# A change to a kernel

A Trainium2 kernel in raw Bass. Each change is traced through the code before it is run; then its result is given, and at the end why.

## The inputs

From the reference program:

~~~python
D_MODEL = 1024
BATCH = 1
SEQ = 512
DEPTH = 2
GRID_W = 64
CTX_LEN = 256
MLA_HEADS = 8
MLA_Q_LORA = 256
MLA_KV_LORA = 128
MLA_NOPE = 64
MLA_ROPE = 32
MLA_V = 64
ROPE_BASE = 10000.0
ATTN_QUERY_BLOCK = 128
FNET_GROUPS = 4
FNET_GROUP_DIM = 128
FNET_WIDTH = FNET_GROUPS * FNET_GROUP_DIM
NAT_HEADS = 8
NAT_HEAD_DIM = 64
NAT_WIDTH = NAT_HEADS * NAT_HEAD_DIM
NAT_WIN_H = 8
NAT_WIN_W = 16
N_BRANCHES = 3
IN_SIZES = (MLA_Q_LORA, MLA_KV_LORA, MLA_ROPE, FNET_WIDTH, NAT_WIDTH, NAT_WIDTH, NAT_WIDTH, N_BRANCHES * D_MODEL)
IN_DIM = sum(IN_SIZES)
N_GROUPS = 4
EXPERTS_PER_GROUP = 8
N_EXPERTS = N_GROUPS * EXPERTS_PER_GROUP
TOP_K = 2
D_EXPERT = 512
MOE_BLOCK = 128
LN_EPS = 1e-6
kernel_name = 'hybrid_mla_fnet_natten_hmoe_dit'
~~~

The reference program's inputs, by name, type and shape:

~~~text
x: float32 [1, 512, 1024]
c: float32 [1, 1024]
ctx: float32 [1, 256, 1024]
c_ctx: float32 [1024]
w_ada: float32 [2, 1024, 6144]
b_ada: float32 [2, 6144]
w_in: float32 [2, 1024, 5536]
b_in: float32 [2, 5536]
q_norm_g: float32 [2, 256]
kv_norm_g: float32 [2, 128]
w_uq: float32 [2, 256, 768]
w_uk: float32 [2, 128, 512]
w_uv: float32 [2, 128, 512]
rpb: float32 [2, 8, 15, 31]
w_o_mla: float32 [2, 512, 1024]
w_o_fnet: float32 [2, 512, 1024]
w_o_nat: float32 [2, 512, 1024]
w_out: float32 [2, 1024, 1024]
b_out: float32 [2, 1024]
ln1_g: float32 [2, 1024]
ln1_b: float32 [2, 1024]
w_rg: float32 [2, 1024, 4]
b_rg: float32 [2, 4]
w_re: float32 [2, 1024, 32]
b_re: float32 [2, 32]
w_gate_e: float32 [2, 32, 1024, 512]
w_up_e: float32 [2, 32, 1024, 512]
w_down_e: float32 [2, 32, 512, 1024]
ln2_g: float32 [2, 1024]
ln2_b: float32 [2, 1024]
~~~

## The kernel

This version passes the check below. Parts that the changes do not touch are left out, as marked.

~~~python
from contextlib import ExitStack
import numpy as np
import concourse.bass as bass
from concourse import mybir
F32 = mybir.dt.float32
I32 = mybir.dt.int32
F32R = mybir.dt.float32r
ALU = mybir.AluOpType
ACT = mybir.ActivationFunctionType
AX_X = mybir.AxisListType.X
P = 128
D = 1024
DEPTH = 2
SEQ, CTX = 512, 256
TOK = SEQ + CTX
NTILES = TOK // P
CTX_TILES = CTX // P
KD = D // P
GRID_W = 64
ROWS = SEQ // GRID_W
Q_LORA, KV_LORA, ROPE, NOPE, VDIM, HEADS = 256, 128, 32, 64, 64, 8
QK = NOPE + ROPE
# ... lines 23 to 25 left out
BCOL = 8
PAIRS = HEADS // 2
# ... lines 28 to 34 left out
MAXB = TOK // P
NX = (2 * TOK) // (P + 1)
# ... lines 37 to 44 left out
MLA_SCALE = float(QK ** -0.5)
NAT_SCALE = float(64 ** -0.5)
NEG = -1.0e30
BLOCKS = [(CTX, SEQ), (0, CTX)]
# ... lines 49 to 53 left out
C_IOTA = C_TOKF + NTILES
C_COS = C_IOTA + P
C_SIN = C_COS + TOK
C_END = C_SIN + TOK
NCONST = 4
def latent_order():
    n = np.arange(SEQ)
    b, r, j = n // (ROWS * BCOL), n // BCOL % ROWS, n % BCOL
    return r * GRID_W + b * BCOL + j
def shape_constants():
    c = np.zeros((P, C_END), np.float32)
    i = np.arange(P)
    c[:, C_ID:C_ID + P] = np.eye(P)
    c[:, C_TRI:C_TRI + P] = i[:, None] < i[None, :]
    c[:, C_ONE:C_ONE + P] = 1.0
    ang = 2 * np.pi * np.outer(i, i) / GDIM
    c[:, C_CSD:C_CSD + GDIM] = np.cos(ang) / np.sqrt(GDIM)
    c[:, C_CSD + GDIM:C_CSD + 2 * GDIM] = np.sin(ang) / np.sqrt(GDIM)
    c[:, C_I4:C_I4 + NG] = np.arange(NG)
    c[:, C_I32:C_I32 + NE] = np.arange(NE)
    c[:, C_EBASE:C_EBASE + NE] = np.arange(NE) * P
    c[:, C_BLK:C_BLK + MAXB - 1] = P * np.arange(1, MAXB)
    c[:, C_J:C_J + NX] = np.arange(NX)
    c[:NE, C_TOP:C_TOP + NE] = np.arange(NE)[:, None] <= np.arange(NE)[None, :]
    c[:NE, C_TOP + NE:C_TOP + 2 * NE] = np.arange(NE)[:, None] < np.arange(NE)[None, :]
    c[:, C_NH:C_NH + 8] = -0.5
    c[:, C_PICK], c[:, C_PICK + 3] = 1.0, 1.0
    c[:, C_TOKF:C_TOKF + NTILES] = np.arange(NTILES)[None, :] * P + i[:, None]
    c[:, C_IOTA:C_IOTA + P] = np.arange(P)
    c[:QK, C_COS:C_COS + TOK] = 1.0
    t = latent_order()
    inv = np.power(np.float32(10000.0), -np.arange(8, dtype=np.float32) / 8)
    for half, pos in enumerate((t // GRID_W, t % GRID_W)):
        a = inv[:, None] * pos[None, :].astype(np.float32)
# ... lines 88 to 94 stand in the diff
        a = 2 * np.pi * (np.outer(k, k) % n) / n
        m = np.stack([np.cos(a), -np.sin(a)]) / np.sqrt(n)
        dft.append(m.reshape(2, n // P, P, n).transpose(2, 0, 1, 3).reshape(P, -1))
    tok = (np.arange(NTILES)[None, :] * P + i[:, None]).astype(np.int32)
    return c, np.concatenate(dft, 1).astype(np.float32), tok, np.zeros((P, SLOTS // P), np.int32)
def program(nc, a, out):
    cst_d, dft_d, tok_d, zero_d = a["cst"], a["dft"], a["tok"], a["zeros"]
    h_d = nc.dram_tensor("h_rows", [TOK, D], F32, kind="Internal").ap()
# ... lines 103 to 105 left out
    rpb_d = nc.dram_tensor("rpb_rows", [HEADS * 15, BCOL, RP], F32, kind="Internal").ap()
    rep_d = nc.dram_tensor("rpb_rep", [HEADS, ROWS, ROWS, BCOL * (RP - 1)], F32, kind="Internal").ap()
    with ExitStack() as ctx:
# ... lines 109 to 114 left out
        A = sb("arena", [P, 167 * KB])
        def ar(kb, n, off=0):
            o = int(kb * KB) + off
            return A[:, o:o + n]
        def ar3(kb, x, y):
            return ar(kb, x * y).rearrange("p (a b) -> p a b", a=x)
        cst = sb("cst", [P, C_END])
        ident = cst[:, C_ID:C_ID + P]
        ones = cst[:, C_ONE:C_ONE + P]
        tri = cst[:, C_TRI:C_TRI + P]
        x_sb = sb("x_sb", [P, NTILES, D])
        krb = sb("krb", [P, 2])
# ... lines 127 to 129 left out
        csT = sb("csT", [P, KD, 2])
        crow = sb("crow", [P, KD, 2])
# ... lines 132 to 156 left out
        W = [ar3(0, KD, 512), ar3(16, KD, 512)]
        hT = ar3(32, KD, TOK)
        ofT = ar3(56, 4, TOK)
        nqT, nkT, nv = ar3(68, 4, TOK), ar3(80, 4, TOK), ar3(92, NTILES, 512)
        cnT = ar3(104, 3, TOK)
        v = ar3(113, NTILES, 512)
        fT = ar3(125, 4, TOK)
        dft = ar(137, 5120)
        XD = ar3(68, NTILES, 1024)
        ucq = ar3(125, NTILES, 384)
        sq = ar(144.5, 384)
        z2 = [ar(157, D), ar(161, D)]
        brq = ar(141, 896)
        mod_sb = ar(80, MOD_FIRST * 512)
        ada = [ar3(kb, 2, 512) for kb in (104, 113, 117, 121)]
        ada_row, mod_stage = ar(108, 512), ar(165, 512)
        mod_acc = [ar3(157, 2, 512), ar3(161, 2, 512)]
        bin_rows, rpb_z, mod_rows = ar(110, P), ar(110.5, P), ar(111, P)
        zeros = ar(165, 512)
# ... lines 176 to 188 stand in the diff
        PRn = [ar(12, 1024), ar(16, 1024)]
        PTn = [[ar3(kb, 4, P) for kb in two] for two in ((20, 22), (24, 110))]
        def by_rows(w):
            return w.rearrange("p (b r j) -> p r b j", r=ROWS, j=BCOL)
        hT_hi, hT_los = rd3(32, KD, TOK), [rd3(125, KD // 2, TOK), rd3(155, KD // 2, TOK)]
        hT_tmp = [rd3(149, 1, TOK), rd3(152, 1, TOK)]
        graw = [ar3(4 * r, KD, P) for r in range(GRAW)]
        ghi, glo = [rd3(16, KD, P), rd3(20, KD, P)], [rd3(24, KD, P), rd3(28, KD, P)]
        def hT_lo(k):
            return hT_los[k // 4][:, k % 4, :]
        oT_mla, oT_nat = ar3(113, 4, TOK), ar3(92, 4, TOK)
        mT = ar3(68, KD, TOK)
        WO = [ar3(104, 4, 512), ar3(137, 4, 512)]
        sg = [ar(145, 512), ar(147, 512)]
        rows = {n: ar(92 + 4 * k, D) for k, n in enumerate(
            ["ln_g", "ln_b", "bout", "ga0", "ga1", "sc0", "sc1", "sh0", "sh1"])}
        tt8, h8, hTt = [ar(32, D), ar(36, D), ar(158, D)], [ar(40, D), ar(44, D)], [ar3(136, KD, P), ar3(140, KD, P)]
        place = [ar3(80 + 3 * k, NTILES, P) for k in range(2)]
        named = [ar3(86 + k, NTILES, NE) for k in range(2)]
        wr = ar3(128, KD, 36)
        brow = ar(128, 36, 288)
        lg = ar(128, 216, 324).rearrange("p (a b) -> p a b", a=NTILES)
        rt = ar(128, 480, 540).rearrange("p (a b) -> p a b", a=NTILES)
        oh = ar(128, 384, 1020).rearrange("p (k a b) -> p k a b", k=2, a=NTILES)
        em = ar(128, 192, 1404).rearrange("p (a b) -> p a b", a=NTILES)
        raw = [ar3(8 * r, 4, 512) for r in range(RAW)]
        whi = [rd3(48 + 16 * r, 4, 512) for r in range(RING)]
        wlo = [rd3(56 + 16 * r, 4, 512) for r in range(RING)]
        xb = [ar(112, D), ar(116, D)]
        xTh = [rd3(120, KD, P), rd3(124, KD, P)]
        xTl = [rd3(128, KD, P), rd3(132, KD, P)]
        aTh = [rd3(136, 4, P), rd3(138, 4, P)]
        aTl = [rd3(140, 4, P), rd3(142, 4, P)]
        sgm = ar(144, FE)
        am = [ar(146, FE), ar(148, FE)]
        yb = [ar(150, D), ar(154, D)]
        wg, wu, wd = ar3(32, KD, FE), ar3(48, KD, FE), ar3(64, 4, D)
        xbT, aT = ar3(104, KD, P), ar3(108, 4, P)
        rows2 = {n: ar(120 + 4 * k, D) for k, n in enumerate(["ln_g", "ln_b", "gf0", "gf1"])}
        yg = [[ar(32, D), ar(36, D)], [ar(40, D), ar(44, D)]]
        t12 = [ar(48, D), ar(52, D)]
# ... lines 230 to 233 left out
        vec_taken = sem("vec_taken")
        act_taken = sem("act_taken")
        slot_taken_v = sem("slot_taken_v")
        chain = sem("dve_chain")
# ... lines 238 to 241 left out
        ada_in, dft_in, mla_in = sem("ada_in"), sem("dft_in"), sem("mla_in")
# ... lines 243 to 313 left out
        def schedule(L):
            items = [(h, t) for h in range(HEADS) for t in qtiles(L)]
            per, steps = len(qtiles(L)), [("head", 0)]
            for i in range(len(items) + 2):
# ... lines 318 to 323 left out
                if i % per == 1 and i // per + 1 < HEADS:
                    steps.append(("head", i // per + 1))
            return steps
        ITEMS = [HEADS * len(qtiles(L)) for L in range(DEPTH)]
# ... lines 328 to 344 left out
            own = [(L, j) for j in range(MOD_FIRST, MOD_CHUNKS)]
            nxt = [(L + 1, j) for j in range(MOD_FIRST) if L + 1 < DEPTH]
            return own + nxt
        def hook_of(L, n):
            return n + 2 if L == 0 else 2 * n + 2
        def MJ(L):
            return sum(len(mod_jobs(k)) for k in range(L))
        def GS(L):
# ... lines 353 to 359 stand in the diff
        mark = {}
        gate_act = []
        gate_vec = []
        CB = [MOD_FIRST + 7 * L for L in range(DEPTH)]
        gate_used = []
        @block.tensor
        def _(pe):
            st = {"g": 0, "chunk": 0, "s": 0}
            def vec(nv_min=0):
                n = len(vgroups)
                if n >= 2:
                    pe.wait_ge(vec_taken, n - 1)
                return vbank[n % 2]
# ... lines 373 to 377 left out
            def close(ins, lst):
                ins.then_inc(groups_done, 1)
                st["g"] += 1
                lst.append(st["g"])
# ... lines 382 to 390 left out
            def modulation(L):
                pe.wait_ge(ada_in, 48 + 16 * L)
                ps = vec()
                last = pe.transpose(ps[:, 0:40], bin_rows[0:40, :], ident[0:40, 0:40])
                close(last, vgroups)
                if L == 0:
                    pe.wait_ge(cond_ready, 1)
                    for j in range(MOD_FIRST):
                        w = chunk()
                        ps = vec()
                        for k in range(KD):
                            last = pe.matmul(ps[0:2, :], csT[:, k, :], w[:, k, :], start=(k == 0), stop=(k == KD - 1))
                        close(last, vgroups)
                        chunk_end()
                pe.wait_ge(mod_back, 32 * (L + 1))
                ps = vec()
                close(pe.transpose(ps[:, 0:32], mod_rows[0:32, :], ident[0:32, 0:32]), vgroups)
            def hook(L):
                h, st["hook"] = st["hook"], st["hook"] + 1
                for n in range(len(mod_jobs(L))):
                    if hook_of(L, n) == h:
                        pe.wait_ge(acc_step, 16 * (MJ(L) + n + 1))
                        ps = vec()
                        for v_ in range(2):
                            last = pe.matmul(ps[0:2, :], cst[:, C_PICK + 2 * v_:C_PICK + 2 * v_ + 2],
                                             mod_acc[n % 2][:, v_, :], start=(v_ == 0), stop=(v_ == 1))
                        close(last, vgroups)
            pe.wait_ge(consts_in, 16 * NCONST)
            modulation(0)
            for L in range(DEPTH):
                qt, qb = qtiles(L), qblocks(L)
                barrier("pe", pe)
                for n, t in enumerate(range(NTILES)):
                    pe.wait_ge(z_ready, ZB(L, "h1") + n + 1)
                    for half in range(2):
# ... lines 426 to 429 left out
                        close(last, agroups)
# ... lines 431 to 433 left out
                for c, (name, blocks) in enumerate((("f", qb), ("nq", qb), ("nk", BLOCKS))):
                    w = chunk()
                    for m in range(4):
                        for o, nn in blocks:
                            ps = act()
                            for k in range(KD):
                                last = pe.matmul(ps[:, 0:nn], w[:, k, m * P:(m + 1) * P], hT[:, k, o:o + nn],
                                                 start=(k == 0), stop=(k == KD - 1))
                            close(last, agroups)
                        hook(L)
                    chunk_end()
                    if name == "f":
                        pe.wait_ge(act_taken, len(agroups))
                        for t in qt:
                            for half in range(2):
                                ps = act()
                                for q in range(2):
                                    g = 2 * half + q
                                    last = pe.matmul(ps[:, q * 256:(q + 1) * 256], fT[:, g, t * P:(t + 1) * P],
                                                     cst[:, C_CSD:C_CSD + 256], start=True, stop=True)
                                close(last, agroups)
# ... lines 455 to 457 left out
                        for g in range(GROUPS):
                            for o, nn in qb:
# ... lines 460 to 468 left out
                                close(last, agroups)
                                mark["dft_done", L] = st["g"]
                            hook(L)
                w = chunk()
                for t in range(NTILES):
                    ps = vec()
                    for k in range(KD):
                        last = pe.matmul(ps[:, 0:384], hT[:, k, t * P:(t + 1) * P], w[:, k, 0:384],
                                         start=(k == 0), stop=(k == KD - 1))
# ... lines 478 to 489 stand in the diff
                    ps = vec()
                    for k in range(KD):
                        last = pe.matmul(ps[:, 0:512], hT[:, k, t * P:(t + 1) * P], w[:, k, :],
                                         start=(k == 0), stop=(k == KD - 1))
                    close(last, vgroups)
                chunk_end()
                for t in range(NTILES):
# ... lines 497 to 500 left out
                    close(last, agroups)
                pe.wait_ge(act_taken, len(agroups))
                pe.wait_ge(mla_in, 16 * NMLA * (L + 1))
                for t in range(NTILES):
                    ps = vec()
                    last = pe.matmul(ps[:, 0:512], cnT[:, 2, t * P:(t + 1) * P], wuv[:, :], start=True, stop=True)
                    close(last, vgroups)
                barrier("pe", pe)
                def finish_heads(src, count):
                    pe.wait_ge(vec_taken, count)
                    for t in qt:
# ... lines 512 to 514 left out
                        close(last, agroups)
                def latent_attention():
                    ib = IB[L]
                    heads = {}
                    turned = {}
                    pe.wait_ge(perm_ready, 2 * L + 2)
                    for step in schedule(L):
                        kind = step[0]
# ... lines 523 to 534 stand in the diff
                                                 cnT[:, 2, o:o + nn], start=True, stop=True)
                                close(last, agroups)
                            heads[h] = (len(vgroups), len(agroups))
                        if kind == "score":
                            _, i, h, t = step
                            nk = TOK if t >= CTX_TILES else CTX
                            pe.wait_ge(vec_taken, heads[h][0])
                            pe.wait_ge(act_taken, heads[h][1])
# ... lines 543 to 545 left out
                            for o, nn in ((0, min(nk, 512)), (512, nk - 512)):
                                if nn > 0:
                                    last = pe.matmul(s[:, o:o + nn], qT[h % 2][0:QK, t * P:(t + 1) * P],
                                                     kT[h % 2][0:QK, o:o + nn], start=True, stop=True)
                            close(last, sgroups)
                        if kind == "turn":
# ... lines 552 to 554 left out
                            ps = vec()
                            for q in range(2):
                                last = pe.transpose(ps[:, q * P:(q + 1) * P], pr[:, q * P:(q + 1) * P], ident)
                            close(last, vgroups)
                            if t >= CTX_TILES:
# ... lines 560 to 563 left out
                                close(last, agroups)
                            turned[i] = (len(vgroups), len(agroups))
                        if kind == "value":
                            _, i, h, t = step
                            pe.wait_ge(vec_taken, turned[i][0])
                            pe.wait_ge(act_taken, turned[i][1])
                            kt = NTILES if t >= CTX_TILES else CTX_TILES
                            ps = vec()
# ... lines 572 to 574 left out
                            close(last, vgroups)
                    finish_heads(o_mla, len(vgroups))
                def grid_attention():
                    nib = NIB(L)
                    turned = {}
                    for step in nat_schedule(L):
# ... lines 581 to 583 left out
                        if kind == "score":
# ... lines 585 to 590 left out
                            elif edge:
                                parts = [(0, 0, 4), (4, CTX + 384, 2), (6, CTX, 2)]
                            else:
                                parts = [(0, CTX + P * lt, 4), (4, 0, 4)]
# ... lines 595 to 602 left out
                            close(last, sgroups)
                        if kind == "turn":
                            for e in range(2):
                                pe.wait_ge(nat_probs, 2 * (nib + i) + e + 1)
                                ps = act() if e else vec()
# ... lines 608 to 610 left out
                                close(last, agroups if e else vgroups)
                            turned[i] = (len(vgroups), len(agroups))
                        if kind == "value":
                            pe.wait_ge(vec_taken, turned[i][0])
# ... lines 615 to 619 left out
                            ps = vec()
# ... lines 621 to 626 left out
                            close(last, vgroups)
                    finish_heads(o_nat, len(vgroups))
# ... lines 629 to 668 left out
                def router(n):
                    pe.wait_ge(rows8_in, 16 * NROWS8 * (L + 1))
# ... lines 671 to 727 left out
                pe.wait_ge(vec_taken, len(vgroups))
# ... lines 729 to 732 left out
                pe.wait_ge(vec_taken, len(vgroups))
# ... lines 734 to 838 left out
        def _(dve):
            st = {"v": 0, "s": 0, "c": 0}
            def link(ins):
                st["c"] += 1
                ins.then_inc(chain, 1)
                dve.wait_ge(chain, st["c"])
            def take():
                n = st["v"]
                dve.wait_ge(groups_done, vgroups[n])
                st["v"] += 1
                return vbank[n % 2]
# ... lines 850 to 858 left out
            def mod_begin(L):
                ps = take()
                dve.tensor_copy(bT[:, :], ps[:, 0:40]).then_inc(vec_taken, 1)
            def mod_chunk(j):
                ps = take()
                cols = slice(j * 512, (j + 1) * 512)
                one = 1.0 if j // 2 == 1 else 0.0
                link(dve.tensor_scalar(mod_sb[0:2, cols], mod_sb[0:2, cols], one, None, ALU.add))
                last = dve.tensor_tensor(mod_sb[0:2, cols], ps[0:2, :], mod_sb[0:2, cols], ALU.add)
                link(last)
                dve.sem_inc(vec_taken, 1)
            def mod_end(L):
                dve.wait_ge(rpb_in, 32 * (L + 1))
                dve.tensor_scalar(rpb_z[0:HEADS * 15, 0:RP], rpb_z[0:HEADS * 15, 0:RP], 1.0 / NAT_SCALE, None,
                                  ALU.mult).then_inc(bias_ready, 1)
                ps = take()
                dve.tensor_copy(modT[:, :, :].rearrange("p v j -> p (v j)"), ps[:, 0:32]).then_inc(vec_taken, 1)
            def mod_form(L, n):
                at = 16 * (MJ(L) + n)
                for i in range(16):
# ... lines 879 to 886 left out
                    dve.scalar_tensor_tensor(acc, ada[q][:, k % 2, :], csT[:, k, v_:v_ + 1],
                                             ada_row if i < 2 else acc, ALU.mult, ALU.add).then_inc(acc_step, 1)
            def mod_take(L, n):
                part = mod_jobs(L)[n][1] // 2
                ps = take()
                if MJ(L) + n:
                    dve.wait_ge(mod_out, 16 * (MJ(L) + n))
                dve.tensor_scalar(mod_stage[0:2, :], ps[0:2, :], 1.0 if part in (1, 4) else 0.0, None, ALU.add
                                  ).then_inc(vec_taken, 1)
# ... lines 896 to 906 left out
            for L in range(DEPTH):
# ... lines 908 to 925 left out
                    if n < jobs:
                        mod_form(L, n)
                dve.wait_ge(mla_in, 16 * NMLA * (L + 1))
                dve.wait_ge(groups_done, mark["dft_done", L])
                for t in range(NTILES):
                    ps = take()
                    dve.tensor_tensor(ucq[:, t, :], ps[:, 0:384], brq[:, 0:384], ALU.add
                                      ).then_inc(vec_taken, 1)
# ... lines 934 to 944 stand in the diff
                        last = dve.tensor_tensor(kT[b][64:96, o:o + nn], kpa[64:96, 0:nn], kpb[64:96, 0:nn], ALU.add)
                    link(last)
                for t in range(NTILES):
                    ps = take()
                    dve.tensor_tensor(nv[:, t, :], ps[:, 0:512], brq[:, 384:896], ALU.add).then_inc(vec_taken, 1)
                dve.wait_ge(vec_taken, st["v"])
                for t in range(NTILES):
                    link(dve.tensor_tensor(sq, ucq[:, t, :], ucq[:, t, :], ALU.mult))
                    dve.tensor_reduce(mv2[:, t, 0:1], sq[:, 0:256], AX_X, ALU.add)
                    link(dve.tensor_reduce(mv2[:, t, 1:2], sq[:, 256:384], AX_X, ALU.add))
                    link(dve.tensor_scalar(mv[:, t, 0:1], mv2[:, t, 0:1], 1.0 / Q_LORA, EPS, ALU.mult, ALU.add))
                    dve.tensor_scalar(mv[:, t, 1:2], mv2[:, t, 1:2], 1.0 / KV_LORA, EPS, ALU.mult, ALU.add
# ... lines 957 to 962 left out
                for t in range(NTILES):
                    ps = take()
                    dve.tensor_copy(v[:, t, :], ps[:, 0:512]).then_inc(vec_taken, 1)
                barrier("dve", dve)
                def latent_attention():
                    ib = IB[L]
                    for step in schedule(L):
                        kind = step[0]
                        if kind == "head":
                            h = step[1]
# ... lines 973 to 986 stand in the diff
                            s = take_slot((ib + i) % 2)
                            k = i % 4
                            link(dve.tensor_reduce(mxs[:, k:k + 1], s[:, 0:nk], AX_X, ALU.max))
                            dve.tensor_scalar(nmx[:, k:k + 1], mxs[:, k:k + 1], -MLA_SCALE, None, ALU.mult
                                              ).then_inc(nmax_ready, 1)
                        if kind == "turn":
                            _, i, h, t = step
                            ps = take()
                            dve.tensor_copy(PT[i % 2][:, 0:2, :].rearrange("p a b -> p (a b)"), ps[:, 0:256]
                                            ).then_inc(vec_taken, 1)
                            dve.wait_ge(probs_ready, ib + i + 1)
                            link(dve.reciprocal(rinv[:, i % 4:i % 4 + 1], rsum[:, i % 4:i % 4 + 1]))
                        if kind == "value":
                            _, i, h, t = step
                            ps = take()
                            dve.tensor_scalar(o_mla[:, t, h * 64:(h + 1) * 64], ps[:, 0:64],
                                              rinv[:, i % 4:i % 4 + 1], None, ALU.mult).then_inc(vec_taken, 1)
                def split_lower(c):
                    dve.wait_ge(hT_split[0], KD * L + c + 1)
                    dve.tensor_tensor(hT_lo(c), hT[:, c, :], hT_tmp[c % 2][:, 0, :].bitcast(F32),
                                      ALU.subtract).then_inc(hT_split[1], 1)
                def grid_attention():
                    nib = NIB(L)
                    for step in nat_schedule(L):
                        kind, i, hp, t = step
                        lt = t - CTX_TILES
                        if kind == "score":
# ... lines 1014 to 1016 left out
                            for e in range(2):
# ... lines 1018 to 1021 left out
                                add = bias[hp % 2][:, ROWS * e:ROWS * e + ROWS, o:o + BCOL * n]
                                dve.tensor_tensor_reduce(w, w, add, -NAT_SCALE, -NEG, ALU.add, ALU.min,
# ... lines 1024 to 1026 left out
                        if kind == "turn":
                            ps = take()
                            n = 4 if lt >= 0 else 2
                            dve.tensor_copy(PTn[i % 2][0][:, 0:n, :].rearrange("p a b -> p (a b)"), ps[:, 0:n * P]
                                            ).then_inc(vec_taken, 1)
# ... lines 1032 to 1034 left out
                        if kind == "value":
                            ps = take()
# ... lines 1037 to 1040 left out
                            last.then_inc(vec_taken, 1)
# ... lines 1042 to 1051 left out
                for jc in range(2):
                    for b in range(3):
                        for m in range(4):
                            if n // len(qb) + 1 < SLICES:
                                gate_lower(n // len(qb) + 1)
                            for o, nn in qb:
                                ps = take()
                                dve.wait_ge(act_taken, gate_act[GS(L) + n])
                                if b == 0:
                                    dve.tensor_tensor(mT[:, 4 * jc + m, o:o + nn], ps[:, 0:nn], sg[n % 2][:, 0:nn],
                                                      ALU.mult).then_inc(vec_taken, 1)
                                else:
                                    dve.tensor_tensor(sg[n % 2][:, 0:nn], ps[:, 0:nn], sg[n % 2][:, 0:nn],
                                                      ALU.mult).then_inc(vec_taken, 1)
                                n += 1
                barrier("dve", dve)
                dve.wait_ge(rows8_in, 16 * NROWS8 * (L + 1))
                nq = len(qt)
                def logits(n):
                    ps = take()
                    dve.tensor_tensor(lg[:, n, :], ps[:, 0:36], brow[:, :], ALU.add).then_inc(vec_taken, 1)
                def residual(n):
# ... lines 1074 to 1079 left out
                    dve.tensor_tensor(T, s[:, :], rows["bout"], ALU.add).then_inc(slot_taken_v, 1)
                    dve.wait_ge(slot_taken_v, before(L) + n + 1)
                    link(dve.tensor_tensor(T, T, rows[f"ga{c}"], ALU.mult))
                    link(dve.scalar_tensor_tensor(T, x_sb[:, t, :], ALPHA, T, ALU.mult, ALU.add))
                    moments(T, t, mv).then_inc(stats_ready, 1)
                residual(0)
                for n, t in enumerate(qt):
# ... lines 1087 to 1091 left out
                    link(dve.tensor_tensor(x_sb[:, t, :], T, rows["ln_b"], ALU.add))
# ... lines 1093 to 1097 left out
                dve.wait_ge(vec_taken, st["v"])
# ... lines 1099 to 1129 left out
                dve.tensor_tensor(em[:, 0:nq, :], oh[:, 0, 0:nq, :], oh[:, 1, 0:nq, :], ALU.add).then_inc(route_v, 1)
# ... lines 1131 to 1154 left out
                dve.tensor_scalar(xe[0:NE, 4 + NX:4 + NX + P], ones[0:NE, :], xe[0:NE, 0:1], None, ALU.mult
                                  ).then_inc(vec_taken, 1)
                ps = take()
                dve.tensor_copy(ids[:, :], ps[:, 0:NE]).then_inc(vec_taken, 1)
# ... lines 1159 to 1164 left out
                dve.tensor_scalar(xe[0:NE, 4:4 + NX], cst[0:NE, C_J:C_J + NX], xe[0:NE, 3:4], None, ALU.is_ge
                                  ).then_inc(vec_taken, 1)
# ... lines 1167 to 1178 left out
                dve.tensor_copy(ctl[0:1, 0:NX + 1], ps[0:1, 0:NX + 1]).then_inc(vec_taken, 1)
# ... lines 1180 to 1252 left out
                def merge(n):
# ... lines 1254 to 1260 left out
                    dve.scalar_tensor_tensor(T, Y[1], wtok[:, n, 1:2], T, ALU.mult, ALU.add).then_inc(t_ready, 1)
# ... lines 1262 to 1266 left out
                for n, t in enumerate(qt):
# ... lines 1268 to 1272 left out
                    dve.tensor_tensor(x_sb[:, t, :], T, rows2["ln_b"], ALU.add).then_inc(x_ready, 1)
# ... lines 1274 to 1278 left out
        def _(act):
            st = {"a": 0, "i": 0}
            def take():
                n = st["a"]
                act.wait_ge(groups_done, agroups[n])
                st["a"] += 1
                return abank[n % 2]
            act.wait_ge(consts_in, 16 * NCONST)
            act.activation(csT[:, :, :], crow[:, :, :], ACT.Sigmoid).then_inc(sig_ready, 1)
            for L in range(DEPTH):
# ... lines 1289 to 1320 left out
                act.wait_ge(mla_in, 16 * NMLA * (L + 1))
# ... lines 1322 to 1328 left out
                def latent_attention():
                    ib = IB[L]
                    for step in schedule(L):
                        kind = step[0]
                        if kind == "head":
                            h = step[1]
                            for o, nn in BLOCKS:
                                ps = take()
                                act.copy(kT[h % 2][0:NOPE, o:o + nn], ps[0:NOPE, 0:nn]).then_inc(act_taken, 1)
# ... lines 1338 to 1354 left out
                def split_first(c):
                    act.copy(hT_tmp[c % 2][:, 0, :], hT[:, c, :]).then_inc(hT_split[0], 1)
                def split_upper(c):
                    act.wait_ge(hT_split[1], KD * L + c + 1)
# ... lines 1359 to 1536 left out
        def _(pool):
            st = {"r": 0, "p": 0, "sum": 0}
            nh = cst[:, C_NH:C_NH + 2]
            def link(ins):
                st["p"] += 1
                ins.then_inc(pchain, 1)
                pool.wait_ge(pchain, st["p"])
            def deviation(var, dst):
                pool.wait_ge(stats_ready, st["r"] + 1)
                tmp = ptmp[:, st["r"] % NTILES:st["r"] % NTILES + 1]
                link(pool.tensor_scalar(tmp, var, EPS, None, ALU.add))
                pool.tensor_tensor(dst, tmp, nh[:, 0:1], ALU.pow).then_inc(rstd_ready, 1)
                st["r"] += 1
            def deviation_and_shift(mean_var, dst, shift):
                pool.wait_ge(stats_ready, st["r"] + 1)
                link(pool.tensor_scalar(ptmp[:, 0:1], mean_var[:, 1:2], EPS, None, ALU.add))
# ... lines 1553 to 1558 left out
            for L in range(DEPTH):
# ... lines 1560 to 1576 left out
                def mod_store(n):
                    of, j = jobs[n]
                    pool.wait_ge(vec_taken, mark["mod_taken", L, n])
# ... lines 1580 to 1583 left out
                    deviation(mv[:, t, 1:2], rstd[:, t:t + 1])
                for n in range(1, len(jobs) + 2):
                    if n < len(jobs):
                        mod_load(n)
                    if n >= 2:
                        mod_store(n - 2)
                pool.wait_ge(mod_out, 16 * MJ(L + 1))
                n = CB[L] + 3
# ... lines 1592 to 1614 stand in the diff
                    if b == 1:
                        barrier("pool", pool)
                    w = bias[b]
                    pool.memset(w[:, :, 32:64], 0.0)
                    pool.memset(w[:, :, 64:96], NEG).then_inc(nat_fill, 1)
                barrier("pool", pool)
                n = 0
                for jc in range(2):
                    for b in range(3):
                        for m in range(4):
                            for o, nn in qb:
                                if b > 0:
                                    pool.wait_ge(vec_taken, gate_vec[GS(L) + n])
# ... lines 1628 to 1630 left out
                                    pool.tensor_tensor(dst, dst, sg[n % 2][:, 0:nn], ALU.add).then_inc(pool_sum, 1)
# ... lines 1632 to 1635 left out
                for n, t in enumerate(qt):
# ... lines 1637 to 1646 left out
                    pool.tensor_tensor(h8[n % 2], h8[n % 2], rows[f"sh{c}"], ALU.add).then_inc(hrow_ready, 1)
# ... lines 1648 to 1655 left out
                pool.wait_ge(vec_taken, mark["ids", L])
# ... lines 1657 to 1701 left out
        def _(sp):
# ... lines 1703 to 1714 left out
            sp.dma_start(cst[:, :], cst_d).then_inc(consts_in, 16)
# ... lines 1716 to 1719 left out
            def mod_loads(L):
# ... lines 1721 to 1727 left out
                with nc.allow_non_contiguous_dma("two copies of the position table"):
                    table = a["rpb"][L].rearrange("h r c -> (h r) c")
                    sp.dma_start(rpb_z[0:HEADS * 15, 15:31], table[:, 7:23]).then_inc(rpb_in, 16)
                    sp.dma_start(rpb_z[0:HEADS * 15, 47:78], table).then_inc(rpb_in, 16)
# ... lines 1732 to 1759 left out
            for L in range(DEPTH):
# ... lines 1761 to 1768 left out
                sp.dma_start(rpb_d, rpb_z[0:HEADS * 15, 0:RP].unsqueeze(1).to_broadcast([HEADS * 15, BCOL, RP])
                             ).then_inc(rows_out, 16)
                sp.wait_ge(rows_out, 16 * (L + 1))
                for r in range(ROWS):
                    sp.dma_start(rep_d[:, :, r, :], bass.AP(
                        rpb_d.tensor, (7 - r) * BCOL * RP,
                        [[15 * BCOL * RP, HEADS], [BCOL * RP, ROWS], [1, BCOL * (RP - 1)]])).then_inc(rep_out, 16)
                load_chunk(w_in[L, :, COL_NK:COL_NK + 512])
                sp.wait_ge(rep_out, 16 * ROWS * (L + 1))
                sp.wait_ge(y_zero, 32)
                sp.wait_ge(groups_done, mark["dft_done", L])
                broadcast(brq[:, 0:384], b_in[L, 0:384]).then_inc(mla_in, 16)
                broadcast(brq[:, 384:896], b_in[L, COL_NV:COL_NV + 512]).then_inc(mla_in, 16)
                with nc.allow_non_contiguous_dma("a few per-partition vectors"):
                    kr = b_in[L, 384:416].rearrange("(p o) -> p o", o=1)
                    sp.dma_start(krb[64:96, 0:1], kr).then_inc(mla_in, 16)
# ... lines 1785 to 1798 stand in the diff
                def load_bias(hp):
                    for e in range(2):
                        w = bias[hp % 2][:, ROWS * e:ROWS * e + ROWS, :]
                        at = (2 * hp + e) * ROWS * ROWS * BCOL * (RP - 1)
                        for hf in range(2):
                            for q, o, n, x in ((0, 0, 32, 15 - 8 * hf), (1, 64 + 16 * hf, 16, 54 + 8 * hf)):
                                sp.dma_start(w[64 * hf:64 * hf + 64, :, o:o + n], bass.AP(
                                    rep_d.tensor, at + x,
# ... lines 1807 to 1949 left out
~~~

## The check

Each version is built for the chip and then run in the instruction-level simulator with its race detector on. The run must end, and the outputs must be finite and agree with the reference within bounds. A version can fail by a data race, a semaphore race, a deadlock, NaN or inf, wrong values, a read of memory that it has not written, or a refusal by the build. The simulator fills memory that was never written with NaN and refuses most reads of bytes that still belong to an earlier tile.

## Change 1, to the kernel above

~~~diff
--- before.py
+++ after.py
@@ -88,7 +88,7 @@
         r = NOPE + 16 * half
         for s, sign in ((0, -1.0), (8, 1.0)):
             c[r + s:r + s + 8, C_COS + CTX:C_COS + TOK] = np.cos(a)
-            c[r + s:r + s + 8, C_SIN + CTX:C_SIN + TOK] = sign * np.sin(a)
+            c[QK - NOPE + r + s:QK - NOPE + r + s + 8, C_SIN + CTX:C_SIN + TOK] = sign * np.sin(a)
     dft = []
     for n in (SEQ, CTX):
         k = latent_order() if n == SEQ else np.arange(n)
@@ -176,13 +176,11 @@
         o_mla, o_nat = ar3(125, NTILES, 512), ar3(137, NTILES, 512)
         qT = [ar(0, TOK), ar(3, TOK)]
         kT = [ar(149, TOK), ar(152, TOK)]
-        ta, tb = ar(6, 512), ar(8, 512)
+        tb = ar(8, 512)
         PR = [ar(12, TOK), ar(15, TOK)]
         PT = [ar3(18, NTILES, P), ar3(21, NTILES, P)]
-        wuq = ar3(155, 2, HEADS * QK)
-        wuqp = ar3(161, 2, HEADS * QK)
+        wuq = ar3(155, 2, HEADS * P)
         wuk, wuv = ar(137, 512), ar(139, 512)
-        wkrp = ar3(134, KD, QK)
         kpa, kpb = ar(144.5, 512), ar(146.5, 512)
         KBIAS = (26, 104)
         bias = [ar3(kb, 2 * ROWS, 96) for kb in KBIAS]
@@ -353,7 +351,7 @@
             return sum(24 * len(qblocks(k)) for k in range(L))
         def PS(L):
             return sum(16 * len(qblocks(k)) for k in range(L))
-        NROWS8, NMLA = 13, 12
+        NROWS8, NMLA = 13, 13
         vgroups, agroups, sgroups = [], [], []
         chunk_used = []
         wo_used = []
@@ -478,12 +476,11 @@
                     close(last, vgroups)
                 pe.wait_ge(perm_ready, 2 * L + 1)
                 for o, nn in BLOCKS:
-                    for wk in (w[:, :, 320:416], wkrp):
-                        ps = vec()
-                        for k in range(KD):
-                            last = pe.matmul(ps[0:QK, 0:nn], wk[:, k, :], hT[:, k, o:o + nn],
-                                             start=(k == 0), stop=(k == KD - 1))
-                        close(last, vgroups)
+                    ps = vec()
+                    for k in range(KD):
+                        last = pe.matmul(ps[:, 0:nn], w[:, k, 320:448], hT[:, k, o:o + nn],
+                                         start=(k == 0), stop=(k == KD - 1))
+                    close(last, vgroups)
                 chunk_end()
                 w = chunk()
                 for t in range(NTILES):
@@ -523,12 +520,11 @@
                         if kind == "head":
                             h = step[1]
                             for o, nn in qb:
-                                for wq in (wuq, wuqp):
-                                    ps = vec()
-                                    for k in range(2):
-                                        last = pe.matmul(ps[0:QK, 0:nn], wq[:, k, h * QK:(h + 1) * QK],
-                                                         cnT[:, k, o:o + nn], start=(k == 0), stop=(k == 1))
-                                    close(last, vgroups)
+                                ps = vec()
+                                for k in range(2):
+                                    last = pe.matmul(ps[:, 0:nn], wuq[:, k, h * P:(h + 1) * P],
+                                                     cnT[:, k, o:o + nn], start=(k == 0), stop=(k == 1))
+                                close(last, vgroups)
                             for o, nn in BLOCKS:
                                 ps = act()
                                 last = pe.matmul(ps[0:NOPE, 0:nn], wuk[:, h * NOPE:(h + 1) * NOPE],
@@ -934,11 +930,9 @@
                 for o, nn in BLOCKS:
                     ps = take()
                     dve.scalar_tensor_tensor(kpa[64:96, 0:nn], ps[64:96, 0:nn], krb[64:96, 0:1],
-                                             cst[64:96, C_COS + o:C_COS + o + nn], ALU.add, ALU.mult
-                                             ).then_inc(vec_taken, 1)
-                    ps = take()
-                    dve.scalar_tensor_tensor(kpb[64:96, 0:nn], ps[64:96, 0:nn], krb[64:96, 1:2],
-                                             cst[64:96, C_SIN + o:C_SIN + o + nn], ALU.add, ALU.mult
+                                             cst[64:96, C_COS + o:C_COS + o + nn], ALU.add, ALU.mult)
+                    dve.scalar_tensor_tensor(kpb[64:96, 0:nn], ps[96:P, 0:nn], krb[96:P, 1:2],
+                                             cst[96:P, C_SIN + o:C_SIN + o + nn], ALU.add, ALU.mult
                                              ).then_inc(vec_taken, 1)
                     dve.wait_ge(vec_taken, st["v"])
                     for b in range(2):
@@ -973,14 +967,12 @@
                             for o, nn in qb:
                                 ps = take()
                                 dve.wait_ge(vec_taken, st["v"] - 1)
-                                dve.tensor_tensor(ta[0:QK, 0:nn], ps[0:QK, 0:nn],
-                                                  cst[0:QK, C_COS + o:C_COS + o + nn], ALU.mult
-                                                  ).then_inc(vec_taken, 1)
-                                ps = take()
-                                link(dve.tensor_tensor(tb[0:QK, 0:nn], ps[0:QK, 0:nn],
-                                                  cst[0:QK, C_SIN + o:C_SIN + o + nn], ALU.mult))
-                                dve.tensor_tensor(qT[h % 2][0:QK, o:o + nn], ta[0:QK, 0:nn], tb[0:QK, 0:nn],
-                                                  ALU.add).then_inc(vec_taken, 1)
+                                dve.tensor_tensor(qT[h % 2][0:QK, o:o + nn], ps[0:QK, 0:nn],
+                                                  cst[0:QK, C_COS + o:C_COS + o + nn], ALU.mult)
+                                link(dve.tensor_tensor(tb[64:96, 0:nn], ps[96:P, 0:nn],
+                                                       cst[96:P, C_SIN + o:C_SIN + o + nn], ALU.mult))
+                                dve.tensor_tensor(qT[h % 2][64:96, o:o + nn], qT[h % 2][64:96, o:o + nn],
+                                                  tb[64:96, 0:nn], ALU.add).then_inc(vec_taken, 1)
                         if kind == "score":
                             _, i, h, t = step
                             nk = TOK if t >= CTX_TILES else CTX
@@ -1592,23 +1584,21 @@
                 pool.wait_ge(w_full[n % 2], 16 * (n // 2 + 1))
                 pool.wait_ge(groups_done, mark["dft_done", L])
                 w = W[n % 2]
-                pool.tensor_copy(wkrp[:, :, 0:NOPE], w[:, :, 320:384])
                 for s in range(2):
                     for hf in range(2):
-                        o, i = NOPE + 16 * hf + 8 * s, 384 + 16 * hf + 8 * (1 - s)
-                        last = pool.tensor_copy(wkrp[:, :, o:o + 8], w[:, :, i:i + 8])
+                        o, i = 416 + 16 * hf + 8 * s, 384 + 16 * hf + 8 * (1 - s)
+                        last = pool.tensor_copy(w[:, :, o:o + 8], w[:, :, i:i + 8])
                 last.then_inc(perm_ready, 1)
                 for t in range(NTILES):
                     pool.wait_ge(stats_ready, st["r"] + 1)
                     pool.tensor_tensor(rms[:, t, :], mv[:, t, :], nh, ALU.pow).then_inc(rstd_ready, 1)
                     st["r"] += 1
                 pool.wait_ge(mla_in, 16 * NMLA * (L + 1))
-                a_, b_ = (w_.rearrange("p k (h c) -> p (k h) c", c=QK) for w_ in (wuq, wuqp))
-                pool.tensor_copy(b_[:, :, 0:NOPE], a_[:, :, 0:NOPE])
+                heads_q = wuq.rearrange("p k (h c) -> p (k h) c", c=P)
                 for s in range(2):
                     for hf in range(2):
-                        o, i = NOPE + 16 * hf + 8 * s, NOPE + 16 * hf + 8 * (1 - s)
-                        last = pool.tensor_copy(b_[:, :, o:o + 8], a_[:, :, i:i + 8])
+                        o, i = QK + 16 * hf + 8 * s, NOPE + 16 * hf + 8 * (1 - s)
+                        last = pool.tensor_copy(heads_q[:, :, o:o + 8], heads_q[:, :, i:i + 8])
                 last.then_inc(perm_ready, 1)
                 barrier("pool", pool)
                 for b in range(2):
@@ -1785,14 +1775,17 @@
                     for hf in range(2):
                         for s in range(2):
                             o, i = 16 * hf + 8 * s, 16 * hf + 8 * (1 - s)
-                            sp.dma_start(krb[64 + o:72 + o, 1:2], kr[i:i + 8, :]).then_inc(mla_in, 16)
+                            sp.dma_start(krb[96 + o:104 + o, 1:2], kr[i:i + 8, :]).then_inc(mla_in, 16)
                     sp.dma_start(gT[:, 0:2], a["q_norm_g"][L].rearrange("(k p) -> p k", p=P)).then_inc(mla_in, 16)
                     sp.dma_start(gT[:, 2:3], a["kv_norm_g"][L].rearrange("(p o) -> p o", o=1)).then_inc(mla_in, 16)
                 sp.dma_start(wuk, a["w_uk"][L]).then_inc(mla_in, 16)
                 sp.dma_start(wuv, a["w_uv"][L]).then_inc(mla_in, 16)
                 load_chunk(w_in[L, :, 0:416])
                 sp.wait_ge(mod_out, 16 * MJ(L + 1))
-                sp.dma_start(wuq, a["w_uq"][L].rearrange("(k p) n -> p k n", p=P)).then_inc(mla_in, 16)
+                for k in range(2):
+                    sp.dma_start(wuq[:, k, :].rearrange("p (h c) -> p h c", c=P)[:, :, 0:QK],
+                                 a["w_uq"][L, k * P:(k + 1) * P, :].rearrange("p (h c) -> p h c", c=QK)
+                                 ).then_inc(mla_in, 16)
                 load_chunk(w_in[L, :, COL_NV:COL_NV + 512])
                 barrier("sp", sp)
                 per = len(qtiles(L))
~~~

### Trace

1. Hunks in order.
   - Sine rows of `cst` move from 64..95 to 96..127.
   - Arena: `ta`, `wuqp` and `wkrp` go; `wuq` becomes `ar3(155, 2, 1024)`.
   - `NMLA` 12 to 13.
   - PE: one key-rope group per block with `w[:, k, 320:448]`, and one query group per block with `wuq[:, k, h*P:(h+1)*P]`.
   - DVE: one `take()` per group; the second op reads `ps[96:P]`.
   - Pool: swapped columns go to `w[:, :, 416:448]` and to columns 96..127 of each head.
   - SP: the swapped `krb` goes to rows 96..127, and `wuq` is loaded by two DMAs.

2. Sine table. `r` is 64 or 80, so `QK - NOPE + r + s` is 96, 104, 112, 120, each eight rows, ending at 128. Old row 64+x becomes 96+x with the same sign. Context columns stay 0 from `np.zeros`. Cosine rows 0..63 are 1.0 from `c[:QK, ...] = 1.0`. The whole of `cst` arrives by one DMA, so rows 96..127 are written.

3. Space and aliasing. `wuq` is 2 x 1024 floats, 8 KiB, arena 155..163, inside the old 155..167 span. The new point is that DMA, and not only Pool, now writes 161..163, where `z2[1]` (161..165) and `mod_acc[1]` (161..165) live. Could the DMA land early? SP has already passed `sp.wait_ge(groups_done, mark["dft_done", L])`, which follows the PE transposes of the h1 rows. It also passes `sp.wait_ge(mod_out, 16 * MJ(L + 1))`; each store follows `pool.wait_ge(vec_taken, mark["mod_taken", L, n])`, hence the PE read of `mod_acc`. `dft` ends at 157 and its readers end at `dft_done`. Those two waits cover the new bytes.

4. Count of `mla_in`. Two `brq` broadcasts, one `kr`, four swapped `krb`, two `gT`, `wuk`, `wuv`, and two `wuq`: 2+1+4+2+2+2 = 13. The waits ask 208 at L=0 and 416 at L=1. The Trainium skill's DMA page says that two DMAs in flight on one semaphore can fill each other's part of the count; every printed wait on `mla_in` is the full count of all its DMAs. Next-layer DMAs sit behind the barriers.

5. The `wuq` load. Destination `wuq[:, k, :]` is [128, 1024], viewed [128, 8, 128], cut to [128, 8, 96]. Source `[L, k*128:(k+1)*128, :]` is [128, 768], viewed [128, 8, 96]. Shapes agree; the last dimension has unit step on both sides, with runs of 384 bytes, so its place outside the non-contiguous block does no harm. Columns 96..127 of each head are left for Pool.

6. Pool on `wuq`. `heads_q` merges k (step 1024) and h (step 128, count 8), which is uniform. For hf=0: s=0 copies 72..79 to 96..103, s=1 copies 64..71 to 104..111. For hf=1: 88..95 to 112..119, 80..87 to 120..127. All 32 columns are written for both k. Sources are below 96, so no copy feeds another. Only the last carries `perm_ready`; does it cover the earlier three? Each Q7 core is FIFO and the instruction completes after all eight, so yes. PE waits `perm_ready >= 2*L + 2` before the first head, and no NaN column reaches the matmul.

7. Pool on `w`. The slot is 512 wide and the chunk holds 416 columns. Pool waits `w_full` and then writes 416..447 from 384..415: 392..399 to 416, 384..391 to 424, 408..415 to 432, 400..407 to 440. PE may still be running the `ucq` groups, which read `w[:, k, 0:384]`: disjoint bytes. The previous user of the slot is behind the load that `w_full` reports, provided `load_chunk` waits for slot release; its body is left out. The key group waits `perm_ready >= 2*L + 1`, and `chunk_end()` comes after it, so a later load does not overtake the Pool write. PSUM rows 64..95 are columns 384..415 and rows 96..127 are 416..447; rows 0..63 go unread.

8. Key rope on DVE. Blocks (256,512) and (0,256): one group, one `take()`, one increment each; PE and DVE totals match. The first op has no increment. The second increments `vec_taken`, and `dve.wait_ge(vec_taken, st["v"])` precedes the `kT` add. Does it cover `kpa`? VectorE is strict FIFO, and `kpb`'s op stands between `kpa`'s write and the add, so its completion follows. Both reads of the bank precede the increment that frees it. The next block's overwrite of `kpa` follows `link(last)`.

9. Operand legality. `kpb[64:96]` takes `ps[96:P]` in PSUM, with SBUF inputs `krb[96:P, 1:2]` and `cst[96:P]`, both in quadrant 3. One tensor input is PSUM, so the two-SBUF-input hang clause does not apply, and the equal-start rule for SBUF inputs holds. Output in quadrant 2 differs from the inputs; the Trainium skill's VectorE page models input and output start quadrants separately, a difference causing at most a hold. `krb` rows come from 96+o with o = 0, 8, 16, 24: all 32 written, with the same swap as the weights.

10. Query rope. Per block: `take()`, wait `vec_taken >= v-1`, cosine product into `qT[0:96]`, sine product into `tb[64:96]` under `link`, then the in-place add over 64..95. The chain wait after the sine product also covers the earlier cosine product by FIFO, so the add reads fresh values. Both add inputs start at 64. The next block's write to `tb` waits on the previous add through `v-1`. First trip, last trip and head 7 follow the same count.

11. `qT` is now written before its final add; could PE still be reading it? For head h, `qT[h % 2]` was last read by scores of head h-2. Head h+1 is issued at `i % per == 1` of head h, after all scores of h-1, and `take()` waits for head h+1's own group in `groups_done`. PE matmuls complete in order, so those reads are over. New scores wait `vec_taken >= heads[h][0]`, reached only after the add. That is closed.

12. Group parity. `heads[h]` and `turned` use `len(vgroups)`, so they follow the smaller count. `vec()` waits n-1, which frees the bank of group n-2. No `hook(L)` lies in the altered PE sections, so the modulation order against DVE is kept. M=128 outputs fill partitions that other `vgroups` already use in full.

13. Weighing. No fault is found on the printed lines. The riskiest new access is the early DMA write to arena 161..163, closed by `sp.wait_ge(mod_out, 16 * MJ(L + 1))` together with the `dft_done` wait; next is the unsignalled cosine product, closed by `link`. Left-out `load_chunk` and hidden uses of removed names remain small doubts. The forecast is that the version passes.

Verdict before the run: it passes the check (chance of passing: 91 in 100).

### Result

The version passed the check. It also gave the right result on a Trainium2 chip.

## Why change 1 passed

A near version failed with a data race:

~~~text
RaceCondition: Single-core race (core 0)
WRITE(arena) without proper synchronization with prior op READ(arena) which is DVE instruction #311, but this WRITE is only synchronized with DVE instructions through #310.
Prior Instruction I-9085 : DVE TensorTensor wait:S[dve_chain]>=35 out=[dt.float32@arena_set+2736384:[[42752, 32], [1, 512]]] in=[dt.float32@arena_set+2736384:[[42752, 32], [1, 512]], dt.float32@arena_set+2738176:[[42752, 32], [1, 512]]] op=AluOpType.add  update:S[vec_taken]++1
[cut]
~~~

From that version to this one:

~~~diff
--- before.py
+++ after.py
@@ -967,4 +967,5 @@
                             for o, nn in qb:
                                 ps = take()
+                                dve.wait_ge(vec_taken, st["v"] - 1)
                                 dve.tensor_tensor(qT[h % 2][0:QK, o:o + nn], ps[0:QK, 0:nn],
                                                   cst[0:QK, C_COS + o:C_COS + o + nn], ALU.mult)
~~~

The spot that breaks most easily is the reuse of `tb` between query blocks. Each block writes `tb[64:96, 0:nn]` and then reads it in the final add. That add has no `link`; it signals only `vec_taken`. The line that keeps the next block's write behind it is `dve.wait_ge(vec_taken, st["v"] - 1)`. After `take()`, `st["v"] - 1` counts every earlier group, so the wait includes the add's increment.

The near version lacks exactly that line. Its message prints the add: 32 partitions, row step 42752. Since 64 x 42752 = 2736128, input 2736384 is column 256, which is `qT[0]` at o = 256, and 2738176 is column 2048, which is `tb`. So #311 is the add of block (256, 512) of an even head. It waits `dve_chain` >= 35, the sine product's link, so #310 is likely that product. The later write is not printed; likely it is the sine product of block (0, 256) into `tb[64:96, 0:256]`, because that block's `qT` columns 0..255 are disjoint from 256..767.

The rule comes from the message: a later DVE write to the same bytes needs a wait that covers the earlier DVE read, or an explicit drain between them, and issue order does not count. The near version on a chip: not run.

The trace in hindsight. The forecast was right. Step 10 decided it: "The next block's write to `tb` waits on the previous add through `v-1`", the very wait the near version lacks. Step 13 ranked the arena write at 161..163 as riskiest and did not list the `tb` reuse, though step 10 had closed it. Recounted: 13 `mla_in` DMAs, waits of 208 and 416, `wuq` over 155..163, all 32 swapped columns written. Step 7 rested on the left-out body of `load_chunk`; steps 3 and 11 lean on partly left-out store and schedule lines. The pass settles, for the simulator, the doubts about `load_chunk` and hidden uses of removed names; the correct chip run is separate evidence.

To carry over. When a change merges PSUM groups and moves or drops `vec_taken` increments around a scratch buffer reused per block, check that the next write to it waits on a semaphore value that includes its last reader on the same engine.
